# A change to a kernel

A Trainium2 kernel in raw Bass. Each change is traced through the code before it is run; then its result is given, and at the end why.

## The inputs

From the reference program:

~~~python
D_MODEL = 1024
BATCH = 1
SEQ = 1024
DEPTH = 1
DEC_BATCH = 1
DEC_SEQ = 256
PAST_LEN = 128
F32 = jnp.float32
HEAD_DIM = 64
MIX_WIDTH = D_MODEL
N_HEADS_A = MIX_WIDTH // (2 * HEAD_DIM)
WIDTH_A = N_HEADS_A * HEAD_DIM
N_HEADS_B = MIX_WIDTH // (2 * HEAD_DIM)
N_KV_B = N_HEADS_B // 4
WIDTH_B = N_HEADS_B * HEAD_DIM
KV_WIDTH_B = N_KV_B * HEAD_DIM
IN_COLS = 3 * WIDTH_A + WIDTH_B + 2 * KV_WIDTH_B
SPLITS = (WIDTH_A, 2 * WIDTH_A, 3 * WIDTH_A, 3 * WIDTH_A + WIDTH_B, 3 * WIDTH_A + WIDTH_B + KV_WIDTH_B)
DILATED_PATTERNS = ((128, 1), (512, 4), (2048, 16))
ROPE_THETA = 500000.0
ROPE_DIMS_A = HEAD_DIM // 4
AXIAL_THETA = 10000.0
GRID_W = 64
Q_BLOCK = 128
N_GROUPS = 4
EXPERTS_PER_GROUP = 8
N_EXPERTS = N_GROUPS * EXPERTS_PER_GROUP
TOP_K_IN_GROUP = 2
D_EXPERT = D_MODEL // 2
MOE_BLOCK = 128
EPS = 1e-6
NEG = -1e30
kernel_name = 'hybrid_dilated_axial_hmoe_encoder'
_drawn_inputs = setup_inputs
def setup_inputs(seed: int = 0) -> dict:
    key = jax.random.key(seed)
    ks = jax.random.split(key, 26)
    D = D_MODEL
    nrm = jax.random.normal
    return {
        'x_prompt': nrm(ks[0], (BATCH, SEQ, D), F32),
        'x_sample': nrm(ks[1], (DEC_BATCH, DEC_SEQ, D), F32),
        'c_prompt': nrm(ks[2], (BATCH, D), F32),
        'c_sample': nrm(ks[3], (DEC_BATCH, D), F32),
        'ln1_g': 1.0 + 0.05 * nrm(ks[4], (DEPTH, D), F32),
        'ln2_g': 1.0 + 0.05 * nrm(ks[5], (DEPTH, D), F32),
        'w_ada': 0.5 * D ** -0.5 * nrm(ks[6], (DEPTH, D, 6 * D), F32),
        'b_ada': 0.02 * nrm(ks[7], (DEPTH, 6 * D), F32),
        'w_in': D ** -0.5 * nrm(ks[8], (DEPTH, D, IN_COLS), F32),
        'w_out': MIX_WIDTH ** -0.5 * nrm(ks[9], (DEPTH, MIX_WIDTH, D), F32),
        'qn_g': 1.0 + 0.05 * nrm(ks[10], (DEPTH, HEAD_DIM), F32),
        'kn_g': 1.0 + 0.05 * nrm(ks[11], (DEPTH, HEAD_DIM), F32),
        'on_a_g': 1.0 + 0.05 * nrm(ks[12], (DEPTH, WIDTH_A), F32),
        'on_b_g': 1.0 + 0.05 * nrm(ks[13], (DEPTH, WIDTH_B), F32),
        'w_rg': D ** -0.5 * nrm(ks[14], (DEPTH, D, N_GROUPS), F32),
        'b_rg': 0.01 * nrm(ks[15], (DEPTH, N_GROUPS), F32),
        'w_re': D ** -0.5 * nrm(ks[16], (DEPTH, D, N_EXPERTS), F32),
        'b_re': 0.01 * nrm(ks[17], (DEPTH, N_EXPERTS), F32),
        'w1': D ** -0.5 * nrm(ks[18], (DEPTH, N_EXPERTS, D, D_EXPERT), F32),
        'w3': D ** -0.5 * nrm(ks[19], (DEPTH, N_EXPERTS, D, D_EXPERT), F32),
        'w2': D_EXPERT ** -0.5 * nrm(ks[20], (DEPTH, N_EXPERTS, D_EXPERT, D), F32),
        'lnf_g': 1.0 + 0.05 * nrm(ks[21], (D,), F32),
        'w_adaf': 0.5 * D ** -0.5 * nrm(ks[22], (D, 2 * D), F32),
        'b_adaf': 0.02 * nrm(ks[23], (2 * D,), F32),
    }
def setup_inputs(seed=0):
    import zlib
    import numpy as np
    out = dict(_drawn_inputs(seed))
    spreads = {}
    factors = {'ln1_g': 4.974,
     'ln2_g': 3.299,
     'qn_g': 8.0,
     'kn_g': 8.0,
     'on_a_g': 4.43,
     'on_b_g': 4.625,
     'b_rg': 37.895,
     'b_re': 8.0}
    for name, (base, spread) in spreads.items():
        noise = np.random.default_rng([zlib.crc32(name.encode()), seed]).standard_normal(out[name].shape)
        drawn = base * np.exp(spread * noise) if base else spread * noise
        out[name] = jnp.asarray(drawn.astype(out[name].dtype))
    for name, factor in factors.items():
        out[name] = (out[name] * factor).astype(out[name].dtype)
    return out
~~~

## The kernel

This version passes the check below. Parts that the changes do not touch are left out, as marked.

~~~python
from contextlib import ExitStack
import numpy as np
import concourse.bass as bass
from concourse import mybir
F32 = mybir.dt.float32
F32R = mybir.dt.float32r
BF16 = mybir.dt.bfloat16
I32 = mybir.dt.int32
ALU = mybir.AluOpType
ACT = mybir.ActivationFunctionType
AX = mybir.AxisListType
P = 128
D = 1024
KC = D // P
S0, S1 = 1024, 256
T = S0 + S1
NT = T // P
NT0 = S0 // P
HD = 64
NHA = NHB = 8
NKVB = 2
NKH = NHA + NKVB
WA = NHA * HD
IN_COLS = 3 * WA + WA + 2 * NKVB * HD
EPS = 1e-6
NG, EPG, NE, FE = 4, 8, 32, 512
HALF = 512
SCALE = HD ** -0.5
VW = HD + 1
BW = HD + 2
VA = NHA * VW
WIN = 256
NOV = (2 * T) // P - 1
NBLK = NE + NOV
NRAW, NEXTRA = 12, 8
BLOCKS = [(0, 512), (512, 1024), (1024, 1536), (1536, 2048), (2048, 2304)]
class Steps:
    def __init__(self, eng, sem):
        self.eng, self.sem, self.base, self.n = eng, sem, 0, 0
# ... lines 40 to 50 left out
class Memory:
# ... lines 52 to 58 left out
    def sb(self, name, shape, dt=F32):
        return self.ctx.enter_context(self.nc.sbuf_tensor(f"{self.prefix}_{name}", shape, dt))
    def ps(self, name, shape=(P, 512), dt=F32):
        return self.ctx.enter_context(self.nc.psum_tensor(f"{self.prefix}_{name}", list(shape), dt))
    def sem(self, name):
        self.owned.append(self.nc.alloc_semaphore(f"{self.prefix}_{name}"))
        return self.owned[-1]
# ... lines 66 to 72 left out
def stage_modulation(nc, w_hi, w_lo, cT, first, x_all, c_all, w_ada, b_ada, ln1_g, w_in, rope_tab, qn_g, kn_g, mods):
    NR = 10
    WHALF = IN_COLS // 2
    NV, NC, NWC = 2, 2 * KC, 2 * KC
    with ExitStack() as ctx:
# ... lines 78 to 80 left out
        ident = m.sb("ident", [2, 2])
# ... lines 82 to 131 left out
        def _(dve):
# ... lines 133 to 144 left out
            for n in range(NWC):
                k, half = divmod(n, 2)
                cols = slice(half * WHALF, (half + 1) * WHALF)
# ... lines 148 to 179 left out
def stage_projection(nc, w_hi, w_lo, cT, first, x_all, mods, rope_tab, w_ada, b_ada, w_adaf, b_adaf, ln2_g, lnf_g, q_dram, k_dram, v_dram):
    CW, KS, NR = 256, 4, 2
    with ExitStack() as ctx:
# ... lines 183 to 190 left out
        ident = m.sb("ident", [P, P])
# ... lines 192 to 205 left out
        PLACE = (slice(0, 512), slice(512, 1024), None, slice(1024, 1536), slice(1536, 1792))
        vectors = [(w_ada, b_ada, v * D, {4: ln2_g}.get(v)) for v in range(2, 6)] + [(w_adaf, b_adaf, 0, None), (w_adaf, b_adaf, D, lnf_g)]
        PARTS = [(v, part) for v in range(len(vectors)) for part in range(D // CW)]
# ... lines 209 to 213 left out
        PLACES = [(t, n) for t in range(NT) for n in ((3, 4, 0, 1, 2) if t == LAST else (0, 1, 2, 3, 4))]
        PLACE_OF = {place: g for g, place in enumerate(PLACES)}
# ... lines 216 to 227 left out
        def _(sp):
# ... lines 229 to 232 left out
            def load_ring(i):
                part, c = divmod(i, KC // KS)
# ... lines 235 to 240 left out
            def load_bias(i):
                v, part = PARTS[i]
                _, b, c0, norm = vectors[v]
                cols = slice(c0 + part * CW, c0 + (part + 1) * CW)
# ... lines 245 to 251 left out
            def store_row(i):
                v, part = PARTS[i]
# ... lines 254 to 262 left out
            def body(t, b, u, s_next, last):
# ... lines 264 to 267 left out
                if peeled and t == NT0 - 2:
                    sp.wait_ge(h_ready, NT0)
                    first.load_mods(sp, mods, 1)
                for n in order(last):
# ... lines 272 to 279 left out
                    if n == 4:
                        sp.wait_ge(staged[4], t + 2)
                        sp.dma_start(k_dram[bass.ts(t, P), WA:WA + 128], stage[:, 1536:1664]).then_inc(stored[4], 16)
                        sp.dma_start(v_dram[bass.ts(t, P), VA:VA + 128], stage[:, 1664:1792]).then_inc(stored[4], 16)
                        continue
                    dst, c, w = stores[n]
# ... lines 286 to 289 left out
                    rows = values[:].rearrange("p h d -> p (h d)") if n == 2 else stage[:, PLACE[n]]
                    sp.dma_start(dst[bass.ts(t, P), c:c + w], rows).then_inc(stored[n], 16)
# ... lines 292 to 321 left out
        def _(act):
# ... lines 323 to 327 left out
            def split_hi(t, b):
                act.wait_ge(tp_ready, t + 1)
                act.copy(hT_hi[:, b].rearrange("p k t -> p (k t)")[:, 0:HALF], tp[:, 0:HALF])
                act.copy(hT_hi[:, b].rearrange("p k t -> p (k t)")[:, HALF:D], tp[:, HALF:D]).then_inc(hi_ready, 1)
            square(0, 0, 0)
            split_hi(0, 0)
            def body(t, b, u, s_next, last):
                if not last:
                    square(t + 1, 1 - b, u + b)
                for n in order(last):
                    lo, hi = BLOCKS[n]
                    act.wait_ge(proj_ready[n], t + 1)
                    act.wait_ge(stored[n], (t + 1) * (16 if n < 4 else 32))
                    if n == 2:
                        act.copy(values[:, :, 0:HD], pp[PLACE_OF[t, n] % 4][:].rearrange("p (h d) -> p h d", d=HD)).then_inc(copied[n], 1)
                    else:
                        act.copy(stage[:, PLACE[n]], pp[PLACE_OF[t, n] % 4][:, 0:hi - lo]).then_inc(copied[n], 1)
# ... lines 345 to 435 left out
        def _(pe):
# ... lines 437 to 443 left out
            def modulate(i):
                if i >= NSLOT:
                    return
                part, c = divmod(i, KC // KS)
                pe.wait_ge(ring_loaded[i % NR], 16 * (i // NR + 1))
                if part >= 2 and c == 0:
                    pe.wait_ge(group_added, KS * (part - 1))
# ... lines 451 to 458 left out
            def body(t, b, u, s_next, last):
                pe.wait_ge(hT_ready, t + 1)
                for n in order(last):
                    lo, hi = BLOCKS[n]
                    if PLACE_OF[t, n] >= 4:
                        t0, n0 = PLACES[PLACE_OF[t, n] - 4]
                        pe.wait_ge(bank_read[n0], t0 + 2)
# ... lines 466 to 477 left out
class Ahead:
    def __init__(self, m):
        self.raw, self.ident = m.sb("raw", [P, NRAW, D]), m.sb("ident", [P, P])
        self.gain = m.sb("gain", [P, KC])
        self.raw_loaded, self.w_loaded = m.sems("raw_loaded", NRAW), m.sems("w_loaded", KC)
        self.o_loaded, self.x_loaded, self.gain_loaded = m.sems("o_loaded", 2), m.sems("x_loaded", 2), m.sem("gain_loaded")
    def load_weights(self, sp, w_out, on_a_g, on_b_g, x_all):
        half = P // 2
        sp.dma_start(self.gain[0:half, :], on_a_g.rearrange("(p k) -> p k", k=KC)).then_inc(self.gain_loaded, 16)
        sp.dma_start(self.gain[half:P, :], on_b_g.rearrange("(p k) -> p k", k=KC)).then_inc(self.gain_loaded, 16)
        for k in range(KC):
            sp.dma_start(self.raw[:, k, :], w_out.rearrange("(p k) n -> p k n", k=KC)[:, k, :]).then_inc(self.w_loaded[k], 16)
        for t in range(2):
            sp.dma_start(self.raw[:, KC + 2 + t, :], x_all[t * P:(t + 1) * P, :]).then_inc(self.x_loaded[t], 16)
    def load_o(self, sp, o_dram):
        for t in range(2):
            sp.dma_start(self.raw[:, KC + t, :], o_dram[t * P:(t + 1) * P, :]).then_inc(self.o_loaded[t], 16)
def stage_dilated(nc, ahead, kT_b, kL_b, v2_b, parts_b, qT_b, ident_f, ident, fold, q_dram, k_dram, v_dram, count_tab, branches, y_dram):
    near_dram, far_dram = branches
    HP, STEPS = NHA // 2, NT0 + 1
    LAST = NHA * STEPS
    PAD = 64
    KW = PAD + S0 + PAD + S1
    SAMPLE = PAD + S0 + PAD
# ... lines 502 to 514 stand in the diff
        sc = [m.ps(f"sc{i}") for i in range(2)]
# ... lines 516 to 525 stand in the diff
        block = ctx.enter_context(nc.Block())
        def turns(i):
# ... lines 528 to 533 stand in the diff
            return range(i, i + 1) if i < 7 else range(2 * i - 7, 2 * i - 5)
# ... lines 535 to 543 stand in the diff
            sp.wait_ge(pads_made, 5)
            sp.dma_start(v_near[64:P, 0].rearrange("p h d -> p (h d)"), va[0:64, :]).then_inc(v_loaded, 16)
            sp.dma_start(v_near[:, 1:NT0].rearrange("p t h d -> p t (h d)"), va[64:S0 - 64, :].rearrange("(t p) n -> p t n", p=P)
                         ).then_inc(v_loaded, 16)
            sp.dma_start(v_near[0:64, NT0].rearrange("p h d -> p (h d)"), va[S0 - 64:S0, :]).then_inc(v_loaded, 16)
            for g in range(2):
                sp.dma_start(v_far[:, 4 * g:4 * g + 4].rearrange("p c h d -> p c (h d)"),
# ... lines 551 to 570 stand in the diff
                    sp.dma_start(far_dram[g * 512:(g + 1) * 512, h, :].rearrange("(p c) d -> p c d", c=4),
                                 ob[:, b, 4 * g:4 * g + 4, 1, :]).then_inc(stored[b], 16)
                sp.dma_start(near_dram[0:S0, h, :].rearrange("(t p) d -> p t d", p=P), ob[:, b, 0:NT0, 0, :]).then_inc(stored[b], 16)
# ... lines 574 to 580 stand in the diff
            pool.memset(v_near[:, 0], 0.0).then_inc(pads_made, 1)
# ... lines 582 to 588 stand in the diff
                pool.wait_ge(q_hi, h + 1)
                pool.tensor_tensor(parts_q[:, h % 2, :, 1, :], q[:, :, cols], parts_q[:, h % 2, :, 0, :].bitcast(F32), ALU.subtract
                                   ).then_inc(q_lo, 1)
            for kv in range(NKVB):
                pool.wait_ge(b_hi, 2 * kv + 1)
# ... lines 594 to 599 left out
            pool.wait_ge(b_hi, 4)
            for kv in range(NKVB):
                step = pool.tensor_tensor(v2_b[:, :, kv, 1, :], q[:, :, kv * HD:(kv + 1) * HD], v2_b[:, :, kv, 0, :].bitcast(F32),
                                          ALU.subtract)
            step.then_inc(b_lo, 1)
# ... lines 605 to 611 stand in the diff
                for c in range(2):
                    step = act.copy(parts_k[:, h % 2, :, c, :], k[:, :, cols])
                step.then_inc(k_hi, 1)
                act.wait_ge(q_loaded[h // 2], 16)
                act.copy(parts_q[:, h % 2, :, 0, :], q[:, :, cols]).then_inc(q_hi, 1)
            def split_hi_b(kv):
                act.wait_ge(kv_loaded, 32)
                act.wait_ge(turned, NGR * (NHA - 1 + kv))
                for c in range(2):
                    step = act.copy(parts_k[:, kv, :, c, :], k[:, :, kv * HD:(kv + 1) * HD])
                step.then_inc(b_hi, 1)
                if kv == 0:
                    act.wait_ge(qb_loaded, 16)
                    act.copy(parts_b[:, :, 0, :].rearrange("p (t a) d -> p t a d", a=2), q[:, 0:4, P:2 * P].rearrange("p t (a d) -> p t a d", d=HD)).then_inc(b_hi, 1)
                    return
                for i in range(NKVB):
                    step = act.copy(v2_b[:, :, i, 0, :], q[:, :, i * HD:(i + 1) * HD])
                step.then_inc(b_hi, 1)
            def keep_turned(h, i):
                n = NGR * h + i
                what, t0, w = turns(i)
                act.wait_ge(turned, n + 1)
                if i == 0 and h >= 2:
                    act.wait_ge(scores_ready, STEPS * (h - 1))
                if what == 2:
# ... lines 637 to 642 stand in the diff
                    act.copy(kL[:, h % 2, c:c + w * P], gp[n % 2][:, 0:w * P]).then_inc(turn_kept, 1)
            def keep_turned_b(i):
                n = NGR * NHA + i
                kv, what, t0 = TURNS_B[i]
                act.wait_ge(turned, n + 1)
                if what == "q":
                    act.copy(qT_b[:].rearrange("p h t -> p (h t)"), gp[n % 2][:]).then_inc(turn_kept, 1)
                    return
                dst = kT_b if what == "k" else kL_b
                if kv is None:
                    act.copy(dst[:, :, S0:T], gp[n % 2][:].rearrange("p (k t) -> p k t", k=NKVB)).then_inc(turn_kept, 1)
                else:
                    act.copy(dst[:, kv, t0 * P:(t0 + 4) * P], gp[n % 2][:]).then_inc(turn_kept, 1)
# ... lines 656 to 663 left out
            act.wait_ge(zeros_made, 1)
            act.activation(warm[:], zeros[:, 0:1], ACT.Exp)
            split_hi(0)
            act.wait_ge(pads_made, 5)
# ... lines 668 to 689 left out
        def _(dve):
            dve.wait_ge(id_made, 2)
            dve.tensor_copy(ident[:], ident_f[:]).then_inc(id_ready, 1)
            dve.tensor_tensor(fold[:], ident_f[:, 0:HD], ident_f[:, HD:P], ALU.add).then_inc(id_ready, 1)
            dve.memset(parts_k[:, :, :, 3, :].bitcast(F32), 0.0).then_inc(pads_made, 1)
            for z in (kT, kL):
                dve.memset(z[:, :, 0:PAD].bitcast(F32), 0.0)
                dve.memset(z[:, :, PAD + S0:SAMPLE].bitcast(F32), 0.0).then_inc(pads_made, 1)
            def mask(n):
                h, i = divmod(n, STEPS)
                if n == 0:
                    dve.wait_ge(counts_loaded, 16)
# ... lines 702 to 721 left out
            def keep_o(g):
                h, j = divmod(g, 3)
                dve.wait_ge(pv_ready, 3 * (g + 1))
                dve.tensor_copy(ob[:, h % 2, 3 * j:3 * j + 3, :, 0:VW],
                                op[g % 2][:, 0:6 * VW].rearrange("p (s x d) -> p s x d", x=2, d=VW)).then_inc(o_kept, 1)
# ... lines 727 to 732 left out
                if n >= 3 and n % 3 == 1:
                    keep_o(n // 3 - 1)
            keep_o(LAST // 3 - 1)
        @block.tensor
        def _(pe):
# ... lines 738 to 744 stand in the diff
                    if what == 2:
                        src = parts_q[:, h % 2, t0 + t].rearrange("p a d -> p (a d)")
                    elif what == 0:
                        src = parts_k[:, h % 2, t0 + t, 0:2].rearrange("p a d -> p (a d)")
                    else:
                        src = parts_k[:, h % 2, t0 + t, 2:4].rearrange("p a d -> p (a d)")
                    mm = pe.transpose(gp[n % 2][:, t * P:(t + 1) * P].bitcast(F32R), src, ident[:])
                mm.then_inc(turned, 1)
            def turn_b(i):
                n = NGR * NHA + i
                kv, what, t0 = TURNS_B[i]
                pe.wait_ge(b_lo, 2 if what == "q" else 1 if kv == 0 else 3)
                pe.wait_ge(turn_kept, n - 1)
                for j in range(4):
                    of, t = (j // 2, NT0 + j % 2) if kv is None else (kv, t0 + j)
                    if what == "q":
                        src = parts_b[:, j].rearrange("p a d -> p (a d)")
                    elif what == "k":
# ... lines 763 to 765 left out
                    mm = pe.transpose(gp[n % 2][:, j * P:(j + 1) * P].bitcast(F32R), src, ident[:])
                mm.then_inc(turned, 1)
            def scores(n):
                h, i = divmod(n, STEPS)
                b = h % 2
                if i == 0:
                    pe.wait_ge(turn_kept, NGR * (h + 1))
# ... lines 773 to 788 stand in the diff
                if n >= 2:
                    pe.wait_ge(pT_kept, n - 1)
                for j in range(4):
                    mm = pe.transpose(tp[n % 2][:, j * P:(j + 1) * P], prob[:, n % 2, j // 2, (j % 2) * P:(j % 2 + 1) * P], ident_f[:])
                mm.then_inc(tp_ready, 1)
            def values(n):
# ... lines 795 to 797 left out
                if n == 0:
                    pe.wait_ge(v_loaded, 16 * 6)
                if n % 3 == 0 and g >= 2:
                    pe.wait_ge(o_kept, g - 1)
                for x in range(2):
                    c = (2 * (n % 3) + x) * VW
# ... lines 804 to 812 left out
            pe.wait_ge(id_ready, 2)
            pe.wait_ge(pads_made, 5)
            for i in range(NGR):
# ... lines 816 to 818 left out
            for n in range(LAST):
# ... lines 820 to 823 left out
                if h + 1 < NHA:
                    for j in turns_at(i):
                        turn(h + 1, j)
                else:
                    for j in turns_b_at(i):
                        turn_b(j)
# ... lines 830 to 838 stand in the diff
    STEPS = [(u, hh) for u, (t, _) in enumerate(UNITS) for hh in (range(G) if MAIN[t] else (None,))]
    LAST, NU = len(STEPS), len(UNITS)
    FIRST_OF = {u: min(n for n, (w, _) in enumerate(STEPS) if w == u) for u in range(NU)}
    END_OF = {u: max(n for n, (w, _) in enumerate(STEPS) if w == u) + 1 for u in range(NU)}
    def chunks(u):
        return (NT0, 0) if MAIN[UNITS[u][0]] else (2, NT0)
    def before(t):
        return sum(MAIN[:t])
    def branch_loads(t):
        return sum(32 if MAIN[i] else 16 for i in range(t % 2, t + 1, 2))
    with ExitStack() as ctx:
        m = Memory(nc, ctx, "gqa")
        q = m.sb("q", [P, 2, WA])
        parts, qT = (parts0, m.sb("parts", [P, NHB, 2, HD], F32R)), (qT0, m.sb("qT", [P, G, P], F32R))
        s, prob = m.sb("s", [P, 2, S0]), m.sb("prob", [P, 2, S0])
        p_hi, p_lo = m.sb("p_hi", [P, 2, NT0, G, P], F32R), m.sb("p_lo", [P, 2, NT0, G, P], F32R)
        oT = m.sb("oT", [P, 2, G, P])
        neg_max, den, rden = m.sb("neg_max", [P, 2, G]), m.sb("den", [P, 4, G]), m.sb("rden", [P, 2, G])
        o = m.sb("o", [P, 2, 2, WA])
# ... lines 858 to 863 stand in the diff
        tp = [m.ps(f"tp{i}") for i in range(2)]
        ot, gp = m.ps("ot"), m.ps("gp")
        names = ("consts", "mso_ready", "rso_ready", "normed", "q_hi", "q_lo", "used", "qT_kept", "scores_ready", "masked", "exped",
                 "pv_ready", "oT_kept", "rden_ready", "o_ready", "gapped", "weighted", "summed", "rsum_ready", "merged", "lowest")
        (consts, mso_ready, rso_ready, normed, q_hi, q_lo, used, qT_kept, scores_ready, masked, exped, pv_ready, oT_kept, rden_ready,
         o_ready, gapped, weighted, summed, rsum_ready, merged, lowest) = (m.sem(n) for n in names)
        tp_ready, hi_kept, lo_kept = m.sems("tp_ready", 2), m.sems("hi_kept", 2), m.sems("lo_kept", 2)
        q_loaded, stored, joined, parts_loaded = (m.sems("q_loaded", 2), m.sems("stored", 2), m.sems("joined", 2),
# ... lines 872 to 874 left out
        for n, (u, hh) in enumerate(STEPS):
            if hh in (2, None) and u >= 2:
                SHARED.append((n, "fold", u - 2))
# ... lines 878 to 882 left out
        def halves(dst, u, hh, half):
            c = NT0 // 2
            if hh is not None:
                return dst[:, u % 2, half * c:(half + 1) * c, hh, :], tp[half][:].rearrange("p (c t) -> p c t", t=P)
            return (dst[:, u % 2, 0:2, 2 * half:2 * half + 2, :], tp[half][:].rearrange("p (h c t) -> p c h t", h=2, t=P))
        @block.sync
        def _(sp):
            def load_q(t):
                sp.dma_start(q[:, t % 2, :], q_dram[TILES[t] * P:(TILES[t] + 1) * P, WA:2 * WA]).then_inc(q_loaded[t % 2], 16)
            def load_branches(t):
                rows = slice(TILES[t] * P, (TILES[t] + 1) * P)
                sp.dma_start(near[:, t % 2], near_dram[rows]).then_inc(parts_loaded[t % 2], 16)
                if MAIN[t]:
                    sp.dma_start(far[:, t % 2], far_dram[rows]).then_inc(parts_loaded[t % 2], 16)
            load_q(1)
            load_branches(0)
# ... lines 899 to 904 stand in the diff
                        sp.wait_ge(stored[b], 16)
                    ahead.load_o(sp, o_dram)
                if t + 1 < NT:
                    if t >= 1:
# ... lines 909 to 911 left out
                sp.dma_start(o_dram[TILES[t] * P:(TILES[t] + 1) * P, 0:WA], o[:, t % 2, 0, :]).then_inc(joined[t % 2], 16)
                if t + 3 < NT:
                    sp.wait_ge(q_lo, t + 1)
                    load_q(t + 3)
                sp.wait_ge(normed, 2 * t + 2)
                sp.dma_start(o_dram[TILES[t] * P:(TILES[t] + 1) * P, WA:2 * WA], o[:, t % 2, 1, :]).then_inc(stored[t % 2], 16)
# ... lines 918 to 927 stand in the diff
                if t >= 2:
                    pool.wait_ge(used, TURN["q", 2 * (t - 2) + 1] + 1)
                pool.tensor_copy(parts[t % 2][:, :, 0, :], v).then_inc(q_hi, 1)
                pool.wait_ge(q_hi, t)
                pool.tensor_tensor(parts[t % 2][:, :, 1, :], v, parts[t % 2][:, :, 0, :].bitcast(F32), ALU.subtract).then_inc(q_lo, 1)
            def join(t):
                b = t % 2
                pool.wait_ge(weighted, before(t) + 1)
                pool.tensor_tensor(near[:, b, :, 0:VW], near[:, b, :, 0:VW], weight[:, 0, :].unsqueeze(2).to_broadcast([P, NHA, VW]), ALU.mult)
                pool.tensor_tensor(far[:, b, :, 0:VW], far[:, b, :, 0:VW], weight[:, 1, :].unsqueeze(2).to_broadcast([P, NHA, VW]), ALU.mult
                                   ).then_inc(summed, 1)
                pool.wait_ge(summed, 2 * before(t) + 1)
                pool.tensor_tensor(near[:, b, :, 0:VW], near[:, b, :, 0:VW], far[:, b, :, 0:VW], ALU.add).then_inc(summed, 1)
            def divide(t):
# ... lines 942 to 945 left out
                pool.tensor_tensor(o[:, b, 0, :].rearrange("p (h d) -> p h d", d=HD), near[:, b, :, 0:HD],
                                   rsum[:].unsqueeze(2).to_broadcast([P, NHA, HD]), ALU.mult).then_inc(merged, 1)
# ... lines 948 to 967 left out
        def _(act):
# ... lines 969 to 982 left out
            def keep_hi(n):
                u, hh = STEPS[n]
                for half in range(2):
# ... lines 986 to 988 left out
                    act.copy(*halves(p_hi, u, hh, half)).then_inc(hi_kept[half], 1)
            def keep_q(n):
                for kind, u in shared_at(n):
                    if kind != "fold":
                        act.wait_ge(used, TURN[kind, u] + 1)
                        act.copy(qT[u % 2][:].rearrange("p h t -> p (h t)"), gp[:]).then_inc(qT_kept, 1)
# ... lines 995 to 999 left out
            def keep_oT(u):
                act.wait_ge(pv_ready, u + 1)
                if u >= 2:
                    act.wait_ge(used, TURN["fold", u - 2] + 1)
                act.copy(oT[:, u % 2].rearrange("p h t -> p (h t)"), ot[:]).then_inc(oT_kept, 1)
# ... lines 1005 to 1018 left out
        def _(dve):
# ... lines 1020 to 1031 left out
            def keep_lo(n):
                u, hh = STEPS[n]
                for half in range(2):
                    dve.wait_ge(hi_kept[half], n + 1)
                    lo, src = halves(p_lo, u, hh, half)
                    hi, _ = halves(p_hi, u, hh, half)
                    dve.tensor_tensor(lo, src, hi.bitcast(F32), ALU.subtract).then_inc(lo_kept[half], 1)
# ... lines 1039 to 1043 left out
            def take_o(u):
                t, kv = UNITS[u]
                dve.wait_ge(used, TURN["fold", u] + 1)
# ... lines 1047 to 1049 left out
                dve.tensor_tensor(o[:, t % 2, 1, kv * G * HD:(kv + 1) * G * HD].rearrange("p (h d) -> p h d", d=HD),
                                  gp[:, 0:G * HD].rearrange("p (h d) -> p h d", d=HD),
                                  rden[:, u % 2, :].unsqueeze(2).to_broadcast([P, G, HD]), ALU.mult).then_inc(o_ready, 1)
# ... lines 1053 to 1110 left out
        def _(pe):
# ... lines 1112 to 1138 left out
            def values(u, part, of):
# ... lines 1140 to 1146 left out
                lo, hi = part * n_ch // of, (part + 1) * n_ch // of
# ... lines 1148 to 1191 left out
def stage_output(nc, ahead, w1, w3, logits, o_dram, x_all, mods, w_rg, b_rg, w_re, b_re,
                 x1, h2_dram):
    NL = NG + NE
    with ExitStack() as ctx:
        m = Memory(nc, ctx, "out")
        w_hi, w_lo = m.sb("w_hi", [P, KC, D], F32R), m.sb("w_lo", [P, KC, D], F32R)
        ring, ring_loaded, gain, ident = ahead.raw, ahead.raw_loaded, ahead.gain, ahead.ident
# ... lines 1199 to 1272 left out
        def _(act):
            act.wait_ge(gain_loaded, 32)
            act.sem_inc(h2_stored, 16)
            def weights_hi(i):
                c, k = divmod(i, KC)
                cols = slice(c * HALF, (c + 1) * HALF)
# ... lines 1279 to 1305 left out
        def _(dve):
            dve.sem_inc(logits_kept, 1)
            def weights_lo(i):
                c, k = divmod(i, KC)
                cols = slice(c * HALF, (c + 1) * HALF)
# ... lines 1311 to 1396 left out
def stage_route(nc, extra, extra_loaded, w2, w3, logits, gates, slots, tokens, overflow):
# ... lines 1398 to 1400 left out
    with ExitStack() as ctx:
# ... lines 1402 to 1412 left out
        v1, v2, v3 = (m.sb(n, [P, NT]) for n in ("v1", "v2", "v3"))
# ... lines 1414 to 1419 left out
        before = m.sb("before", [P, NT + 1, NE], BF16)
# ... lines 1421 to 1451 left out
        def _(sp):
            for n in range(NEXTRA):
                w, k = (w2[0], FE // P) if n < NEXTRA // 2 else (w3[1], KC)
                rows = slice(n, n + 1) if n < NEXTRA // 2 else slice(2 * n - NEXTRA, 2 * n - NEXTRA + 2)
# ... lines 1456 to 1565 left out
def stage_experts(nc, raw, raw_loaded, extra, extra_loaded, tokens, h2_dram, w1, w3, w2, y_dram):
    FC = FE // P
    CH, NSPL = D, 6
    with ExitStack() as ctx:
        m = Memory(nc, ctx, "exp")
        w_hi, w_lo = m.sb("w_hi", [P, NSPL, CH], F32R), m.sb("w_lo", [P, NSPL, CH], F32R)
        rows = m.sb("rows", [P, 2], I32)
# ... lines 1573 to 1577 left out
        ident = m.sb("ident", [P, P])
        pa, pb, thp = m.ps("pa"), m.ps("pb"), m.ps("thp")
        py, txp = m.ps("py", (P, D)), m.ps("txp", (P, D))
# ... lines 1581 to 1624 left out
        def _(sp):
            def body(e, b=None, turn=None):
                for c in chunks(e):
# ... lines 1628 to 1630 left out
                    dst, loaded, _ = raw_at(e, c)
# ... lines 1632 to 1811 left out
def stage_overflow(nc, tokens, overflow, h2_dram, w1, w3, w2, y_dram):
    FC = FE // P
    with ExitStack() as ctx:
        m = Memory(nc, ctx, "ovf")
        w1_sb, w3_sb, w2_sb = m.sb("w1", [P, KC, FE]), m.sb("w3", [P, KC, FE]), m.sb("w2", [P, FC, D])
        rows = m.sb("rows", [P, 1], I32)
        xg, xT = m.sb("xg", [P, D]), m.sb("xT", [P, KC, P])
        u, hm, hT, y = m.sb("u", [P, FE]), m.sb("hm", [P, FE]), m.sb("hT", [P, FC, P]), m.sb("y", [P, D])
        ident = m.sb("ident", [P, P])
        pa, pb, thp = m.ps("pa"), m.ps("pb"), m.ps("thp")
        py, txp = m.ps("py", (P, D)), m.ps("txp", (P, D))
        names = ("id_made", "w_loaded", "rows_ready", "x_loaded", "tx_ready", "xT_ready", "ab_ready", "silued", "hm_ready",
                 "th_ready", "hT_ready", "y_ready", "y_kept", "y_stored", "carried")
        (id_made, w_loaded, rows_ready, x_loaded, tx_ready, xT_ready, ab_ready, silued, hm_ready, th_ready, hT_ready, y_ready,
         y_kept, y_stored, carried) = (m.sem(n) for n in names)
# ... lines 1827 to 1834 left out
        def _(sp):
            sp.sem_inc(y_stored, 16)
            def body(j):
# ... lines 1838 to 1845 left out
                sp.dma_start(y_dram[bass.ts(NE + j, P), :], y[:]).then_inc(y_stored, 16)
# ... lines 1847 to 1850 left out
        def _(pool):
            make_identity(nc, pool, ident, id_made)
            def body(j):
                pool.wait_ge(y_stored, 16 * (j + 1))
                pool.sem_inc(carried, 1)
                pool.tensor_copy(rows[:], tokens[:, bass.ds(NE + j, 1)]).then_inc(rows_ready, 1)
# ... lines 1857 to 1862 left out
        def _(act):
            def body(j):
# ... lines 1865 to 1867 left out
                act.copy(y[:], py[:]).then_inc(y_kept, 1)
# ... lines 1869 to 1881 left out
        def _(pe):
            pe.wait_ge(id_made, 2)
# ... lines 1884 to 1905 left out
def stage_combine(nc, raw, gates, slots, x1, y_dram, mods, out):
    NY, NM, AHEAD = 3, 3, 4
    with ExitStack() as ctx:
# ... lines 1909 to 1913 left out
        rows = m.sb("rows", [P, NT, 2], I32)
        ident, gate = m.sb("ident", [P, P]), m.sb("gate", [P, NT, 2, P])
        mix = [m.ps(f"mix{i}", (P, D)) for i in range(NM)]
        names = ("eps_made", "id_made", "rows_ready", "gate_ready", "mixed", "gated", "x2_ready", "ms_ready", "rstd_ready", "scaled", "res_ready")
        (eps_made, id_made, rows_ready, gate_ready, mixed, gated, x2_ready, ms_ready, rstd_ready, scaled, res_ready) = (m.sem(n) for n in names)
# ... lines 1919 to 1924 left out
        def _(sp):
            def load_mods(s, which):
                for dst, v in which:
                    sp.dma_start(dst[:, s, :], mods[s, v, :].unsqueeze(0).to_broadcast([P, D])).then_inc(
# ... lines 1929 to 1942 left out
        def _(pool):
            pool.tensor_copy(rows[:].rearrange("p t i -> p i t"), slots[:]).then_inc(rows_ready, 1)
# ... lines 1945 to 1963 left out
        def _(act):
            act.wait_ge(id_made, 2)
# ... lines 1966 to 2016 left out
def hybrid_encoder_kernel(nc, x_all, c_all, ln1_g, ln2_g, w_ada, b_ada, w_in, w_out, qn_g, kn_g, on_a_g, on_b_g,
# ... lines 2018 to 2021 left out
    q, k, v = scratch("q", (T, WA + NHB * HD)), scratch("k", (T, NKH * HD)), scratch("v", (T, VA + NKVB * HD))
    branches = scratch("near", (T, NHA, BW)), scratch("far", (S0, NHA, BW))
    o, h2 = scratch("o", (T, D)), scratch("h2", (T, D))
    y = scratch("y", (NBLK * P, D))
    with ExitStack() as ctx:
# ... lines 2027 to 2029 left out
        stage_modulation(nc, w_hi, w_lo, cT, first, x_all, c_all, w_ada, b_ada, ln1_g, w_in, rope_tab, qn_g, kn_g, mods)
        stage_projection(nc, w_hi, w_lo, cT, first, x_all, mods, rope_tab, w_ada, b_ada, w_adaf, b_adaf, ln2_g, lnf_g, q, k, v)
    late = ExitStack()
    ahead = Ahead(Memory(nc, late, "ahead"))
    with ExitStack() as ctx:
        m = Memory(nc, ctx, "kv")
        kT, kL, v2 = m.sb("kT", [P, NKVB, T], F32R), m.sb("kL", [P, NKVB, T], F32R), m.sb("v2", [P, NT, NKVB, 2, HD], F32R)
# ... lines 2037 to 2043 stand in the diff
        logits, gates = m.sb("logits", [P, NT, NG + NE]), m.sb("gates", [P, 2, NT])
        slots, tokens = m.sb("slots", [P, 2, NT], I32), m.sb("tokens", [P, NBLK], I32)
        overflow = m.sb("overflow", [1, NOV + 1], I32)
        with ExitStack() as ring_ctx:
            raw, raw_loaded = ahead.raw, ahead.raw_loaded
            stage_output(nc, ahead, w1, w3, logits, o, x_all, mods, w_rg, b_rg, w_re, b_re,
# ... lines 2050 to 2053 left out
            stage_experts(nc, raw, raw_loaded, extra, extra_loaded, tokens, h2, w1, w3, w2, y)
        stage_overflow(nc, tokens, overflow, h2, w1, w3, w2, y)
        stage_combine(nc, raw, gates, slots, x1, y, mods, out)
# ... lines 2057 to 2103 left out
~~~

## The check

Each version is built for the chip and then run in the instruction-level simulator with its race detector on. The run must end, and the outputs must be finite and agree with the reference within bounds. A version can fail by a data race, a semaphore race, a deadlock, NaN or inf, wrong values, a read of memory that it has not written, or a refusal by the build. The simulator fills memory that was never written with NaN and refuses most reads of bytes that still belong to an earlier tile.

## Change 1, to the kernel above

~~~diff
--- before.py
+++ after.py
@@ -502,13 +502,16 @@
     NGR = STEPS
     with ExitStack() as ctx:
         m = Memory(nc, ctx, "dil")
-        rows = ahead.raw[:].rearrange("p s d -> p (s d)")
-        q, k = (rows[:, i * NT * WA:(i + 1) * NT * WA].rearrange("p (t n) -> p t n", n=WA) for i in range(2))
+        flat = ahead.raw[:].rearrange("p s d -> p (s d)")
+        sizes = (NT * 2 * P, NT * 2 * P, 7 * WIN, WIN, (NT0 + 1) * VA)
+        q, k, counts, zeros, v_near = (flat[:, sum(sizes[:i]):sum(sizes[:i + 1])] for i in range(len(sizes)))
+        q, k = (z.rearrange("p (t n) -> p t n", n=2 * P) for z in (q, k))
+        counts, v_near = counts.rearrange("p (n w) -> p n w", w=WIN), v_near.rearrange("p (t h d) -> p t h d", h=NHA, d=VW)
+        far_k, far_l = m.sb("far_k", [P, 2, 4, WIN], F32R), m.sb("far_l", [P, 2, 4, WIN], F32R)
         parts_k = m.sb("parts_k", [P, 2, NT, 4, HD], F32R)
         parts_q = m.sb("parts_q", [P, 2, NT, 2, HD], F32R)
         qT, kT, kL = m.sb("qT", [P, 2, T], F32R), m.sb("kT", [P, 2, KW], F32R), m.sb("kL", [P, 2, KW], F32R)
-        v_near, v_far, v_sam = m.sb("v_near", [P, NT0 + 1, NHA, VW]), m.sb("v_far", [P, NT0, NHA, VW]), m.sb("v_sam", [P, 2, NHA, VW])
-        counts, zeros = rows[:, 2 * NT * WA:2 * NT * WA + 7 * WIN].rearrange("p (n w) -> p n w", w=WIN), rows[:, 2 * NT * WA + 7 * WIN:]
+        v_far, v_sam = m.sb("v_far", [P, NT0, NHA, VW]), m.sb("v_sam", [P, 2, NHA, VW])
         s, prob, pT = m.sb("s", [P, 2, 2, WIN]), m.sb("prob", [P, 2, 2, WIN]), m.sb("pT", [P, 2, 4, P])
         ob = m.sb("ob", [P, 2, STEPS, 2, BW])
         warm = m.sb("warm", [P, 1])
@@ -516,10 +519,10 @@
         tp = [m.ps(f"tp{i}") for i in range(2)]
         op = [m.ps(f"op{i}") for i in range(2)]
         gp = [m.ps(f"gp{i}") for i in range(2)]
-        names = ("id_made", "id_ready", "zeros_made", "pads_made", "zeros_stored", "counts_loaded", "v_loaded", "kv_loaded",
+        names = ("id_made", "id_ready", "zeros_made", "pads_made", "counts_loaded", "v_loaded", "kv_loaded",
                  "qb_loaded", "k_hi", "q_hi", "k_lo", "q_lo", "b_hi", "b_lo", "turned", "turn_kept", "scores_ready", "masked",
                  "exped", "tp_ready", "pT_kept", "pv_ready", "o_kept")
-        (id_made, id_ready, zeros_made, pads_made, zeros_stored, counts_loaded, v_loaded, kv_loaded, qb_loaded, k_hi, q_hi,
+        (id_made, id_ready, zeros_made, pads_made, counts_loaded, v_loaded, kv_loaded, qb_loaded, k_hi, q_hi,
          k_lo, q_lo, b_hi, b_lo, turned, turn_kept, scores_ready, masked, exped, tp_ready, pT_kept, pv_ready, o_kept
          ) = (m.sem(n) for n in names)
         q_loaded, k_loaded, stored = m.sems("q_loaded", HP), m.sems("k_loaded", HP), m.sems("stored", 2)
@@ -528,6 +531,10 @@
             return i // 3, 4 * (i % 3), min(4, NT - 4 * (i % 3))
         TURNS_B = [(0, "k", 0), (0, "k", 4), (0, "low", 0), (0, "low", 4), (0, "q", 0), (1, "k", 0), (1, "k", 4), (1, "low", 0),
                    (1, "low", 4), (None, "k", NT0), (None, "low", NT0)]
+        def far_copy(h, i):
+            what, t0, w = turns(i)
+            dst = (far_k, far_l)[what][:, h % 2, :, t0 * P // 4:(t0 + w) * P // 4]
+            return dst, gp[(NGR * h + i) % 2][:, 0:w * P].rearrange("p (m c) -> p c m", c=4)
         def turns_at(i):
             return range((3 * i + 1) // 2, (3 * i + 4) // 2) if i < 6 else ()
         def turns_b_at(i):
@@ -535,9 +542,12 @@
         @block.sync
         def _(sp):
             def load_heads(hp):
-                cols = slice(hp * P, (hp + 1) * P)
-                sp.dma_start(k[:, :, cols], k_dram[:, cols].rearrange("(t p) n -> p t n", p=P)).then_inc(k_loaded[hp], 16)
-                sp.dma_start(q[:, :, cols], q_dram[:, cols].rearrange("(t p) n -> p t n", p=P)).then_inc(q_loaded[hp], 16)
+                cols, at = slice(hp * P, (hp + 1) * P), slice(hp % 2 * P, (hp % 2 + 1) * P)
+                if hp >= 2:
+                    sp.wait_ge(k_lo, 2 * hp - 2)
+                    sp.wait_ge(q_lo, 2 * hp - 2)
+                sp.dma_start(k[:, :, at], k_dram[:, cols].rearrange("(t p) n -> p t n", p=P)).then_inc(k_loaded[hp], 16)
+                sp.dma_start(q[:, :, at], q_dram[:, cols].rearrange("(t p) n -> p t n", p=P)).then_inc(q_loaded[hp], 16)
             load_heads(0)
             sp.dma_start(counts.rearrange("p n w -> p (n w)"), count_tab).then_inc(counts_loaded, 16)
             va = v_dram[:, 0:VA]
@@ -551,20 +561,18 @@
                              va[g * 512:(g + 1) * 512, :].rearrange("(p c) n -> p c n", c=4)).then_inc(v_loaded, 16)
             sp.dma_start(v_sam[:].rearrange("p t h d -> p t (h d)"), va[S0:T, :].rearrange("(t p) n -> p t n", p=P)
                          ).then_inc(v_loaded, 16)
-            for hp in range(1, HP):
-                load_heads(hp)
-            sp.wait_ge(zeros_made, 1)
-            sp.dma_start(y_dram[NE * P:NBLK * P, :].rearrange("(p b) (r d) -> p (b r) d", p=P, d=WIN),
-                         zeros[:].unsqueeze(1).to_broadcast([P, NOV * D // WIN, WIN])).then_inc(zeros_stored, 16)
+            load_heads(1)
             for h in range(NHA):
                 b = h % 2
-                if h == 2:
-                    sp.wait_ge(k_lo, 2)
+                if h in (1, 3):
+                    load_heads(2 + h // 2)
+                if h == 4:
+                    sp.wait_ge(k_lo, 6)
                     sp.dma_start(k[:, :, 0:P], k_dram[:, WA:WA + P].rearrange("(t p) n -> p t n", p=P)).then_inc(kv_loaded, 16)
-                    sp.wait_ge(q_lo, 2)
+                    sp.wait_ge(q_lo, 6)
                     sp.dma_start(q[:, :, 0:P], v_dram[:, VA:VA + P].rearrange("(t p) n -> p t n", p=P)).then_inc(kv_loaded, 16)
-                if h == 4:
-                    sp.wait_ge(q_lo, 4)
+                if h == 6:
+                    sp.wait_ge(q_lo, 8)
                     sp.dma_start(q[:, 0:4, P:2 * P], q_dram[0:P, WA:2 * WA].rearrange("p (t n) -> p t n", n=P)).then_inc(qb_loaded, 16)
                 for g in range(2):
                     sp.wait_ge(o_kept, 3 * h + 2 + g)
@@ -574,7 +582,6 @@
                 sp.dma_start(near_dram[S0:T, h, :].rearrange("(t p) d -> p t d", p=P), ob[:, b, NT0, :, :]).then_inc(stored[b], 16)
             for b in range(2):
                 sp.wait_ge(stored[b], 64 * (NHA // 2))
-            sp.wait_ge(zeros_stored, 16)
         @block.gpsimd
         def _(pool):
             make_identity(nc, pool, ident_f, id_made)
@@ -582,7 +589,7 @@
             pool.memset(v_near[:, NT0], 0.0).then_inc(pads_made, 1)
             pool.memset(zeros[:], 0.0).then_inc(zeros_made, 1)
             for h in range(NHA):
-                cols = slice(h * HD, (h + 1) * HD)
+                cols = slice(h % 4 * HD, (h % 4 + 1) * HD)
                 pool.wait_ge(k_hi, h + 1)
                 pool.tensor_tensor(parts_k[:, h % 2, :, 2, :], k[:, :, cols], parts_k[:, h % 2, :, 0, :].bitcast(F32), ALU.subtract
                                    ).then_inc(k_lo, 1)
@@ -605,7 +612,7 @@
         @block.scalar
         def _(act):
             def split_hi(h):
-                cols = slice(h * HD, (h + 1) * HD)
+                cols = slice(h % 4 * HD, (h % 4 + 1) * HD)
                 act.wait_ge(k_loaded[h // 2], 16)
                 if h >= 2:
                     act.wait_ge(turned, NGR * (h - 1))
@@ -637,6 +644,8 @@
                     act.copy(qT[:, h % 2, t0 * P:(t0 + w) * P], gp[n % 2][:, 0:w * P]).then_inc(turn_kept, 1)
                     return
                 c = SAMPLE if t0 == NT0 else PAD + t0 * P
+                if t0 < NT0:
+                    act.copy(*far_copy(h, i))
                 if what == 0:
                     act.copy(kT[:, h % 2, c:c + w * P], gp[n % 2][:, 0:w * P]).then_inc(turn_kept, 1)
                 else:
@@ -738,7 +747,7 @@
             def turn(h, i):
                 n = NGR * h + i
                 what, t0, w = turns(i)
-                pe.wait_ge(q_lo if what == 2 else k_lo, h + 1)
+                pe.wait_ge(q_lo if what == 2 else k_lo if what else k_hi, h + 1)
                 if n >= 2:
                     pe.wait_ge(turn_kept, n - 1)
                 for t in range(w):
@@ -773,16 +782,19 @@
                 if n >= 2:
                     pe.wait_ge(masked, n - 1)
                 for x in range(2):
+                    near_keys = slice(SAMPLE, SAMPLE + WIN) if i == NT0 else slice(i * P, i * P + WIN)
+                    hi, lo = kT[:, b, near_keys], kL[:, b, near_keys]
                     if i == NT0:
-                        rows, keys = slice(S0 + x * P, S0 + (x + 1) * P), slice(SAMPLE, SAMPLE + WIN)
+                        rows = slice(S0 + x * P, S0 + (x + 1) * P)
                     elif x == 0:
-                        rows, keys = slice(i * P, (i + 1) * P), slice(i * P, i * P + WIN)
+                        rows = slice(i * P, (i + 1) * P)
                     else:
                         g, c = divmod(i, 4)
-                        rows, keys = slice(g * 512 + c, (g + 1) * 512, 4), slice(PAD + c, PAD + S0, 4)
+                        rows = slice(g * 512 + c, (g + 1) * 512, 4)
+                        hi, lo = far_k[:, b, c, :], far_l[:, b, c, :]
                     out = sc[n % 2][:, x * WIN:(x + 1) * WIN]
-                    pe.matmul(out, qT[:, b, rows], kT[:, b, keys], start=True, stop=False)
-                    mm = pe.matmul(out, qT[:, b, rows], kL[:, b, keys], start=False, stop=True)
+                    pe.matmul(out, qT[:, b, rows], hi, start=True, stop=False)
+                    mm = pe.matmul(out, qT[:, b, rows], lo, start=False, stop=True)
                 mm.then_inc(scores_ready, 1)
             def p_transposes(n):
                 pe.wait_ge(exped, n + 1)
@@ -830,9 +842,10 @@
                 if n:
                     values(n - 1)
             values(LAST - 1)
-def stage_grouped(nc, ahead, w_out, on_a_g, on_b_g, x_all, kT, kL, v2, parts0, qT0, ident_f, ident, fold, q_dram, branches, o_dram):
+def stage_grouped(nc, y_dram, ahead, w_out, on_a_g, on_b_g, x_all, kT, kL, v2, parts0, qT0, ident_f, ident, fold, q_dram, branches, o_dram):
     near_dram, far_dram = branches
     G = NHB // NKVB
+    NZ = NOV
     TILES = (0, 1, 2, NT0, 3, 4, NT0 + 1, 5, 6, 7)
     MAIN = [tile < NT0 for tile in TILES]
     UNITS = [(t, kv) for t in range(NT) for kv in range(NKVB)]
@@ -858,6 +871,8 @@
         near, far = m.sb("near", [P, 2, NHA, BW]), m.sb("far", [P, 2, NHA, BW])
         low, gap, weight = m.sb("low", [P, NHA]), m.sb("gap", [P, 2, NHA]), m.sb("weight", [P, 2, NHA])
         rsum = m.sb("rsum", [P, NHA])
+        zeros = m.sb("zeros", [P, WIN])
+        zeros_made, zeros_stored = m.sem("zeros_made"), m.sem("zeros_stored")
         zero, neghalf = m.sb("zero", [P, 1]), m.sb("neghalf", [P, 1])
         osq, mso, rso = m.sb("osq", [P, WA]), m.sb("mso", [P, 2]), m.sb("rso", [P, 2])
         sc = [m.ps(f"sc{i}", (P, S0)) for i in range(2)]
@@ -899,6 +914,12 @@
             load_q(2)
             ahead.load_weights(sp, w_out, on_a_g, on_b_g, x_all)
             for t in range(NT):
+                if 1 <= t < 1 + NZ:
+                    if t == 1:
+                        sp.wait_ge(zeros_made, 1)
+                    part = slice(NE * P + (t - 1) * NOV * P // NZ, NE * P + t * NOV * P // NZ)
+                    sp.dma_start(y_dram[part, :].rearrange("(p b) (r d) -> p (b r) d", p=P, d=WIN),
+                                 zeros[:].unsqueeze(1).to_broadcast([P, NOV * D // (WIN * NZ), WIN])).then_inc(zeros_stored, 16)
                 if t == 4:
                     for b in range(2):
                         sp.wait_ge(joined[b], 16)
@@ -918,10 +939,12 @@
             for b in range(2):
                 sp.wait_ge(stored[b], 16 * (NT // 2))
                 sp.wait_ge(joined[b], 16 * (NT // 2))
+            sp.wait_ge(zeros_stored, 16 * NZ)
         @block.gpsimd
         def _(pool):
             pool.memset(zero[:], 0.0).then_inc(consts, 1)
             pool.memset(neghalf[:], -0.5).then_inc(consts, 1)
+            pool.memset(zeros[:], 0.0).then_inc(zeros_made, 1)
             def split_q(t):
                 pool.wait_ge(q_loaded[t % 2], 16 * ((t - 1) // 2 + 1 if t % 2 else t // 2))
                 v = q[:, t % 2, :].rearrange("p (h d) -> p h d", d=HD)
@@ -2037,7 +2060,7 @@
         partsB, qTB = m.sb("parts", [P, NHB, 2, HD], F32R), m.sb("qT", [P, NHB // NKVB, P], F32R)
         ident_f, ident, fold = ahead.ident, m.sb("ident", [P, P], F32R), m.sb("fold", [P, HD])
         stage_dilated(nc, ahead, kT, kL, v2, partsB, qTB, ident_f, ident, fold, q, k, v, count_tab, branches, y)
-        stage_grouped(nc, ahead, w_out, on_a_g, on_b_g, x_all, kT, kL, v2, partsB, qTB, ident_f, ident, fold, q, branches, o)
+        stage_grouped(nc, y, ahead, w_out, on_a_g, on_b_g, x_all, kT, kL, v2, partsB, qTB, ident_f, ident, fold, q, branches, o)
     with ExitStack() as ctx:
         m = Memory(nc, ctx, "route")
         x1 = m.sb("x1", [P, NT * D])
~~~

### Trace

**Step 1. The hunks in order.**
- 502: `ahead.raw` is recarved into q, k, counts, zeros and v_near. `far_k`/`far_l` are added and the separate v_near tensor goes.
- 516: `zeros_stored` leaves the dilated stage.
- 528: new `far_copy`, which reads `gp`.
- 535, 551: `load_heads` becomes a two-slot ring, the kv and q_b loads move later, and the zero store of y leaves.
- 574: its wait leaves.
- 582, 605: columns become `h % 4`.
- 637: `keep_turned` makes a second copy.
- 738: high-part turns wait on `k_hi`.
- 773: far scores read far_k/far_l.
- 830, 858, 899, 918: the grouped stage gains `y_dram`, `NZ`, zeros, two semaphores, a split store and a final wait.
- 2037: the call passes y.

**Step 2. Does the carving of raw fit?** Raw holds 12 × 1024 = 12288 words per partition. The sizes are 2560, 2560, 1792, 256 and 9 × 520 = 4680, and they sum to 11848. The pieces are disjoint, and 4680 splits as 9·8·65. The generator over `(q, k)` takes its tuple before the names are rebound. `ahead.load_weights` refills raw only from the grouped stage's sync stream. This fits.

**Step 3. Space in the dilated stage.** The outer tensors take 49696 (ahead) plus 37632 (kv) = 87328 B. The stage takes far 16384, parts_k 20480, parts_q 10240, qT 10240, kT and kL 22528, v_far 16640, v_sam 4160, s/prob/pT 12288, ob 9504 and warm 4, which is 122468. The total is 209796 against about 212992. The change removes 18720 and adds 16384, so the stage shrinks.

**Step 4. Can a load overwrite heads still being read?** Heads 0,1 use columns 0:128, heads 2,3 use 128:256, heads 4,5 use 0:128 again. `load_heads(2)` waits for `k_lo` 2 and `q_lo` 2, and `load_heads(3)` waits for 4 of each. Pool increments `k_lo` after `pool.wait_ge(k_hi, h + 1)` and its own read of k, so `k_lo` 2 covers the reads by both engines of heads 0 and 1; `q_lo` does the same behind `q_hi`. The kv load waits for 6, past heads 4 and 5. The q_b load waits for `q_lo` 8, past heads 6 and 7. The overwrites are ordered.

**Step 5. Can the later q_b load starve ScalarE?** Sync reaches h = 6 after `o_kept` 18, which VectorE makes at n = 55, head 6 step 1. `split_hi_b(0)` waits for `qb_loaded`. Where ScalarE calls it stands in left-out lines 668–689, somewhere between the turns of head 6 and step 0 of head 7. A call before about head 6 step 1 would stall; the printed lines do not settle it. This stays open.

**Step 6. Are the far copies right?** For i = 0, `far_copy` takes 512 columns of gp as `(m c) -> c m`, giving a destination of [P, 4, 128] at m 0:128. For i = 1 it fills 128:256, and i = 2 (t0 = 8) is skipped. So `far_k[:, b, c, m]` is key 4m + c, the same keys as the old slice `PAD + c, PAD + S0, 4`. Low parts i = 3, 4 go to far_l. The old slot is protected by `act.wait_ge(scores_ready, STEPS * (h - 1))` at i = 0, which comes before the copy. PE reads after `turn_kept` reaches NGR·(h+1); that increment sits on the later ScalarE copy, and the Trainium skill's PSUM page calls ScalarE's queue strict FIFO. Bank gp is not rewritten before `turn_kept` n − 1.

**Step 7. Is the wait on `k_hi` enough?** A turn with what = 0 reads parts 0:2, which are the two ScalarE copies in `split_hi`, the last of which increments `k_hi`. Turns of the low part still wait on `k_lo`, and part 3 is made under `pads_made`. When ScalarE rewrites the slot for h + 2, `turned` has counted the low turns, which themselves waited for pool's read. Nothing is lost.

**Step 8. Is the matmul operand right for each step?** At i = 8 both x take SAMPLE keys. At x = 0 the near window of 256 is used, at x = 1 far_k/far_l for g, c. Output width stays 256 per x. This holds.

**Step 9. Grouped zeros: who writes, and is one part well shaped?** Pool's memset fills zeros and increments `zeros_made`, and sync waits for 1 at t == 1. NOV = 2·1280 // 128 − 1 = 19, so NZ = 19. For t = 1, part is rows NE·128 + 0 to NE·128 + 128. The left view is [128, 4, 256], and the right broadcast count is 19·1024 // (256·19) = 4. Shapes agree. Space here is about 204 KB with the new 1024 B, outside the close band.

**Step 10. How many parts are issued?** The store stands inside `for t in range(NT)` with NT = 1280 // 128 = 10, under `1 <= t < 1 + NZ`, that is 1 ≤ t < 20. Trip t = 0 issues none. Trip t = 1 issues rows 0:128 of the overflow region, t = 5 issues 512:640, and t = 9 issues 1024:1152. The loop then ends, with 9 parts issued. Parts 10 to 19 would need t = 10 to 19, which the loop never gives.

**Step 11. What does the final wait ask?** `sp.wait_ge(zeros_stored, 16 * NZ)` asks for 16 · 19 = 304. Nine DMAs bring 9 · 16 = 144. `zeros_stored` is a fresh semaphore of this stage and only that DMA increments it in the code shown; the left-out lines of the stage are unchanged and cannot name it. So the sync engine stops at 304 with 144, on every schedule, and the block never ends.

**Step 12. Does something fail before that?** The missing zero rows 1152:2432 of y would matter only in a later stage, which is not reached. The open point of step 5 would also be a hang. No race was found in the earlier steps.

**Step 13. Weighing.** The certain fault is the count: 19 parts are awaited and a loop of ten trips can issue nine. The forecast is that the run will stop in the grouped stage with sync waiting on `zeros_stored`.

Verdict before the run: it deadlocks (chance of passing: 2 in 100).

### Result

The version deadlocked.

~~~text
DeadlockException: Deadlock detected!
simulate(): machine quiescent with 5 timeline(s) still parked — deadlock:
  The program has branches, so an instruction said to be still to come may never run.
  Core 0: SP is stuck at I-9883 (UnconditionalBranch, just after kernel.py:938): gqa_zeros_stored (Sem126) is 144 and must be >= 304. Everything found on this core that adds to it has run; SP I-6599 (DMACopy, kernel.py:921) is the last in program order.
  Core 0: PL is stuck at I-9897 (EventSemaphore, just before kernel.py:57): barrier_Pool_Activation_PE_DVE_SP_gather (Sem96) is 3 and must be >= 4. SP I-9894 (Drain) would add 1, but comes 1 instruction after I-9883, where SP is stuck; 52 more instructions would add to it.
  Core 0: ACT is stuck at I-9889 (EventSemaphore, just after kernel.py:1027): barrier_Pool_Activation_PE_DVE_SP_release (Sem97) is 0 and must be >= 1. PL I-9898 (EventSemaphore, just before kernel.py:57) would add 4, but comes 1 instruction after I-9897, where PL is stuck; 13 more instructions would add to it.
  Core 0: PE is stuck at I-9891 (EventSemaphore, just after kernel.py:1189): barrier_Pool_Activation_PE_DVE_SP_release (Sem97) is 0 and must be >= 1. PL I-9898 (EventSemaphore, just before kernel.py:57) would add 4, but comes 1 instruction after I-9897, where PL is stuck; 13 more instructions would add to it.
  ... the rest is left out
~~~

## Trying a fix

Steps 10 and 11 found this. SP's own line in the message gives `gqa_zeros_stored` 144 against 304: nine DMAs at 16 where `NZ` 19 are awaited. Every trip of `NT` must take its share; lowering only the wait would leave rows of y unwritten.

~~~diff
--- before.py
+++ after.py
@@ -915,8 +915,8 @@
             ahead.load_weights(sp, w_out, on_a_g, on_b_g, x_all)
             for t in range(NT):
-                if 1 <= t < 1 + NZ:
-                    if t == 1:
-                        sp.wait_ge(zeros_made, 1)
-                    part = slice(NE * P + (t - 1) * NOV * P // NZ, NE * P + t * NOV * P // NZ)
+                if t == 0:
+                    sp.wait_ge(zeros_made, 1)
+                for z in range(t * NZ // NT, (t + 1) * NZ // NT):
+                    part = slice(NE * P + z * NOV * P // NZ, NE * P + (z + 1) * NOV * P // NZ)
                     sp.dma_start(y_dram[part, :].rearrange("(p b) (r d) -> p (b r) d", p=P, d=WIN),
                                  zeros[:].unsqueeze(1).to_broadcast([P, NOV * D // (WIN * NZ), WIN])).then_inc(zeros_stored, 16)
~~~

The ten ranges start at 0, 1, 3, 5 and so on to 17 and end at 19, so each part goes out once, over 128 rows and with four repeats, and the count ends at 304. The wait at trip 0 needs only Pool's third memset, which waits for nothing. No bytes of SBUF are added. The remaining risk is a later fault, in values or in a stage not yet reached; the dilated stage has already run through. Chance of passing: 90 in 100.

The patched version passed the check.

The patched version passed, so all 19 parts are issued and the final wait is met; it was not run on a chip. This cures the fault and keeps both `NZ` and the split, giving up the start at trip 1 and the one part per trip. "Every trip of `NT` must take its share" is too strong: `(t + 1) * NZ // NT` uses all ten, but fewer trips would serve if together they issued all 19 parts.

## Why change 1 failed

The rule comes from the code and the message: a wait must not exceed the sum of the increments that its program issues. Before the change, one store in the dilated stage covered all the blocks, and `sp.wait_ge(zeros_stored, 16)` asked for exactly its increment, so no loop's trip count entered the sum.

A chip would hang too. The Trainium skill's page on debugging hangs lists unsatisfiable semaphore waits as a cause, and no printed line adds the missing 160.

The trace in hindsight. The forecast was right, and steps 10 and 11 decided it. The sums recount: 11848 words in raw, 209796 bytes in the dilated stage, and 203640 bytes for the "about 204 KB" of the grouped stage.

Step 5 rested on left-out lines and stayed open. The result settles that doubt for the simulator: SP stopped in the grouped stage, so the dilated stage had ended. The patched version keeps that load order unchanged. Step 12's unwritten rows 1152:2432 were never met in the failing run, and the patched version zeroes them.

To carry over. When one store is split into parts issued inside an existing loop, count the trips that the loop really gives (here 9 of the 19 parts). Check that number against both the final wait and the rows covered.
